# Transformer layer: differential attention, gated recurrence, convolutional gated MLP, two layer norms

A Trainium2 kernel in Tile, and a series of changes to it. Each change is traced through the code, then its result is given.

The kernel splits the fp32 operands of its weight products into a high and a low float32r part and forms each such product from three matmuls in PSUM. A Python loop over `PLAN` emits the projections of x, while a clock advanced by `tick` interleaves attention, recurrence and `split_mix` generators between their matmuls. The out projection and first norm give ys and x1; the up projection then runs four plain tile pairs and forty `Pair` objects that use seven block products each, staged by `step`, and stores the hidden tiles to `hidd`. The down projection runs in chunks of 20, 20 and 4 hidden tiles and ends in the second norm. Rotating slots per tag ("a", "t", "ps", "raw", "whi", "wlo") hold the tiles, and the order between engines comes from tracked reads and writes of those tiles.

## The inputs

The reference program's inputs, by name, type and shape:

~~~text
x: float32 [1, 512, 2048]
w_in: float32 [1, 2048, 5120]
rg_conv_w: float32 [1, 4, 1024]
rg_conv_b: float32 [1, 1024]
rg_gate_a_w: float32 [1, 16, 64, 64]
rg_gate_a_b: float32 [1, 1024]
rg_gate_x_w: float32 [1, 16, 64, 64]
rg_gate_x_b: float32 [1, 1024]
rg_lambda: float32 [1, 1024]
lam_q1: float32 [1, 64]
lam_k1: float32 [1, 64]
lam_q2: float32 [1, 64]
lam_k2: float32 [1, 64]
subln_g: float32 [1, 128]
w_out: float32 [1, 2048, 2048]
ln_mix_g: float32 [1, 2048]
ln_mix_b: float32 [1, 2048]
w_up: float32 [1, 2048, 11264]
ffn_conv_w: float32 [1, 3, 11264]
ffn_conv_b: float32 [1, 11264]
w_down: float32 [1, 5632, 2048]
ln_ffn_g: float32 [1, 2048]
ln_ffn_b: float32 [1, 2048]
~~~

## The kernel

This version passes the check below.

~~~python
import math
from contextlib import ExitStack
import concourse.bass as bass
import concourse.tile as tile
from concourse import mybir
from concourse._compat import with_exitstack
from concourse.bass_utils import run_bass_kernel_spmd as _run
from concourse.masks import make_identity
F32 = mybir.dt.float32
F32R = mybir.dt.float32r
AF = mybir.ActivationFunctionType
ALU = mybir.AluOpType
PSUM = bass.MemoryType.PSUM
P = 128
S = 512
D = 2048
KT = D // P
RG = 1024
RGT = RG // P
H = 8
DH = 64
QB = S // P
DFF = 5632
FT = DFF // P
CHUNKS = [20, 20, 4]
ALPHA = 2.0 ** 0.25
LN_EPS = 1e-5
RMS_EPS = 1e-5
LAM_INIT = 0.8 - 0.6 * math.exp(-0.3 * 0)
NEG = -3.4028234663852886e38
C_CONVW = 0
C_CONVB = C_CONVW + RGT * 4
C_BA = C_CONVB + RGT
C_BX = C_BA + RGT
C_LAM = C_BX + RGT
C_SUB = C_LAM + RGT
C_G1 = C_SUB + 1
C_B1 = C_G1 + KT
C_G2 = C_B1 + KT
C_B2 = C_G2 + KT
C_FW = C_B2 + KT
C_FB = C_FW + 2 * FT * 3
C_LQ = C_FB + 2 * FT
NC_ = C_LQ + 4 * DH
A_BUFS = 62
T_BUFS = 12
RAW_BUFS = 3
RAW_UP = 6
W_BUFS = 3
TK = 0.65
LAG = 5.0
WARM = 7
HALF = S // 2
AHEAD = 5
PLAN = [
    ("v", 0), ("qk", 0), ("x", 0), ("x", 1), ("rec", 0), ("qk", 1), ("g", 0), ("g", 1),
    ("qk", 2), ("x", 2), ("x", 3), ("rec", 1), ("qk", 3), ("g", 2), ("g", 3),
    ("v", 1), ("qk", 4), ("x", 4), ("x", 5), ("rec", 2), ("qk", 5), ("x", 6), ("x", 7),
    ("rec", 3), ("qk", 6), ("qk", 7), ("g", 4), ("g", 5), ("g", 6), ("g", 7),
]
PLAIN = 4
PRODUCTS = ["p1", "p5", "p6", "p2", "p7", "p3", "p4"]
POOL_DT = [2, 5, 8, 11, 14]
DVE_DT = [3, 7, 11, 15]
ORDER = [8, 9, 10, 11, 12, 13, 0, 1, 2, 3, 4, 5, 14, 15, 6, 7]
def f32(ap):
    return ap.bitcast(F32)
@with_exitstack
def trunk_kernel(ctx, tc, xT, w_qkg, w_v, gate_w, w_out0, w_out, w_up0, w_up, w_down, consts, out):
    nc = tc.nc
    const = ctx.enter_context(tc.tile_pool(name="const", bufs=1))
    wp = ctx.enter_context(tc.tile_pool(name="wp", bufs=1))
    act = ctx.enter_context(tc.tile_pool(name="act", bufs=1))
    tmp = ctx.enter_context(tc.tile_pool(name="tmp", bufs=1))
    early = ctx.enter_context(ExitStack())
    rawp = early.enter_context(tc.tile_pool(name="rawp", bufs=1))
    att = early.enter_context(tc.tile_pool(name="att", bufs=1))
    dram = ctx.enter_context(tc.tile_pool(name="dram", bufs=1, space=bass.MemoryType.DRAM))
    psum = ctx.enter_context(tc.tile_pool(name="psum", bufs=1, space=PSUM))
    def bank():
        return psum.tile([P, S], F32, tag="ps", bufs=8, name="ps")
    def a_tile(dt=F32R, name="a"):
        return act.tile([P, S], dt, tag="a", bufs=A_BUFS, name=name)
    def t_tile(dt=F32, name="t"):
        return tmp.tile([P, S], dt, tag="t", bufs=T_BUFS, name=name)
    def small(n, name="sm"):
        return tmp.tile([P, n], F32, tag="sm", bufs=16, name=name, padded_shape=[P, 8])
    def split(src, hi=None, lo=None, mk=a_tile):
        hi = mk(F32R, "hi") if hi is None else hi
        lo = mk(F32R, "lo") if lo is None else lo
        nc.scalar.activation(hi, src, AF.Copy)
        nc.vector.tensor_tensor(lo, src, f32(hi), ALU.subtract)
        return hi, lo
    def mm3(ps, w, x, first, last, onto=False):
        for n, (a, b) in enumerate(((w[0], x[0]), (w[0], x[1]), (w[1], x[0]))):
            nc.tensor.matmul(
                ps, a, b, start=first and n == 0, stop=last and n == 2, skip_group_check=onto
            )
    clock = [0.0]
    side = []
    def spawn(gen, delay):
        side.append([clock[0] + delay, gen])
    def tick(us):
        clock[0] += us
        for task in list(side):
            while task[0] <= clock[0]:
                try:
                    task[0] = clock[0] + next(task[1])
                except StopIteration:
                    side.remove(task)
                    break
    class Weights:
        def __init__(self):
            self.srcs, self.raws, self.parts = [], [], []
            self.pool, self.bufs, self.hold = rawp, RAW_BUFS, False
        def push(self, srcs, keep=False):
            self.srcs.extend((src, keep) for src in srcs)
        def push_tile(self, w, keep=False):
            self.push([w[:, n * 1024 : (n + 1) * 1024] for n in range(2)], keep)
        def raw(self):
            return self.pool.tile([P, 1024], F32, tag="raw", bufs=self.bufs, name="raw")
        def pair(self):
            return [
                wp.tile([P, 1024], F32R, tag=f"w{z}", bufs=W_BUFS, name=f"w{z}") for z in ("hi", "lo")
            ]
        def load(self, upto=RAW_BUFS):
            while self.srcs and len(self.raws) < upto and not self.hold:
                raw = self.raw()
                src, keep = self.srcs.pop(0)
                n = src.shape[-1]
                nc.sync.dma_start(raw[:, :n], src)
                self.raws.append((raw, n, keep))
        def split(self):
            raw, n, keep = self.raws.pop(0)
            halves = []
            if not keep:
                pair = self.pair()
            for i in range(n // 512):
                c = slice(i * 512, (i + 1) * 512)
                to = [None, None] if keep else [z[:, c] for z in pair]
                halves.append(split(raw[:, c], *to))
            self.parts.append(halves)
        def take(self):
            self.load()
            while self.raws and len(self.parts) < 2:
                self.split()
                self.load()
            return self.parts.pop(0)
    W = Weights()
    cst = const.tile([P, NC_], F32, name="cst")
    def col(i, n=1):
        return cst[:, i : i + n]
    ident = const.tile([P, P], F32, name="ident")
    ones = const.tile([P, P], F32, name="ones")
    ones_r = const.tile([P, P], F32R, name="ones_r")
    eps_ln = const.tile([P, 1], F32, name="eps_ln")
    eps_rms = const.tile([P, 1], F32, name="eps_rms")
    ndist = const.tile([P, S + P], F32, name="ndist")
    nlam = const.tile([P, 1], F32, name="nlam")
    subg = const.tile([P, 1], F32, name="subg")
    c8 = const.tile([P, RGT], F32, name="c8")
    nc8 = const.tile([P, RGT], F32, name="nc8")
    def constants():
        make_identity(nc, ident)
        nc.vector.memset(ones, 1.0)
        nc.vector.tensor_copy(ones_r, ones)
        nc.vector.memset(eps_ln, LN_EPS)
        nc.vector.memset(eps_rms, RMS_EPS)
        ndi = t_tile(mybir.dt.int32, "ndi")
        nc.gpsimd.iota(ndi, pattern=[[1, S]], base=-(S - P), channel_multiplier=-1)
        nc.gpsimd.tensor_copy(ndist[:, :S], ndi)
        nc.gpsimd.memset(ndist[:, S:], NEG)
        nc.gpsimd.affine_select(
            out=ndist[:, S - P : S],
            in_=ndist[:, S - P : S],
            compare_op=ALU.is_ge,
            fill=NEG,
            base=0,
            pattern=[[-1, P]],
            channel_multiplier=1,
        )
        lam_p = small(2, "lam_p")
        lprod = t_tile(F32, "lprod")
        for i in range(2):
            o = C_LQ + 2 * i * DH
            nc.vector.tensor_tensor(
                lprod[:, i * DH : (i + 1) * DH], col(o, DH), col(o + DH, DH), ALU.mult
            )
            nc.vector.reduce_sum(
                lam_p[:, i : i + 1], lprod[:, i * DH : (i + 1) * DH], axis=mybir.AxisListType.X
            )
        lam_e = small(2, "lam_e")
        nc.scalar.activation(lam_e, lam_p, AF.Exp)
        nc.vector.tensor_tensor(nlam, lam_e[:, 1:2], lam_e[:, 0:1], ALU.subtract)
        nc.vector.tensor_scalar_add(nlam, nlam, -LAM_INIT)
        nc.vector.tensor_scalar_mul(subg, col(C_SUB), 1.0 - LAM_INIT)
        lam = col(C_LAM, RGT)
        labs = small(RGT, "labs")
        nc.scalar.activation(labs, lam, AF.Abs)
        u = small(RGT, "u")
        nc.scalar.activation(u, labs, AF.Exp, scale=-1.0)
        den = small(RGT, "den")
        nc.vector.tensor_scalar_add(den, u, 2.0)
        nc.vector.reciprocal(den, den)
        s_ = small(RGT, "s")
        nc.vector.tensor_tensor(s_, u, den, ALU.mult)
        s2 = small(RGT, "s2")
        nc.vector.tensor_tensor(s2, s_, s_, ALU.mult)
        poly = small(RGT, "poly")
        nc.vector.memset(poly, 1.0 / 19.0)
        for k in range(17, 0, -2):
            nc.vector.tensor_tensor(poly, poly, s2, ALU.mult)
            nc.vector.tensor_scalar_add(poly, poly, 1.0 / k)
        nc.vector.tensor_tensor(poly, poly, s_, ALU.mult)
        lmin = small(RGT, "lmin")
        nc.vector.tensor_scalar(lmin, lam, 0.0, 8.0, ALU.min, ALU.mult)
        nc.vector.scalar_tensor_tensor(c8, poly, -16.0, lmin, ALU.mult, ALU.add)
        nc.vector.tensor_scalar_mul(nc8, c8, -1.0)
    mix = [None] * KT
    x = [None] * KT
    warm = t_tile(F32R, "warm")
    nc.vector.memset(f32(warm), 0.0)
    wps = bank()
    for _ in range(WARM):
        nc.tensor.matmul(wps, warm[:, :P], warm, start=True, stop=True)
    vt = [None] * QB
    def load_x(kt):
        if kt < KT:
            x[kt] = t_tile(F32, "xraw")
            nc.sync.dma_start(x[kt], xT[kt])
    def v_proj(n):
        pv = [bank() for _ in range(QB)]
        if n == 0:
            load_x(0)
            W.load(1)
            load_x(1)
            W.load(2)
            load_x(2)
            load_x(3)
            W.load(3)
        for unit in range(KT // 2):
            if n == 0:
                x[2 * unit] = split(x[2 * unit])
            parts = W.take()
            if n + unit == 0:
                parts += W.take()
            if n == 0:
                x[2 * unit + 1] = split(x[2 * unit + 1])
                load_x(2 * unit + 4)
                load_x(2 * unit + 5)
            for i in range(2):
                kt = 2 * unit + i
                for tt in range(QB):
                    xs = [z[:, tt * P : (tt + 1) * P] for z in x[kt]]
                    mm3(pv[tt], xs, parts[i], kt == 0, kt == KT - 1)
                tick(4 * TK)
            if n == 0 and unit == 0:
                nc.sync.dma_start(cst, consts)
            if n == 0 and unit == 4:
                constants()
        for tt in range(QB):
            vt[tt] = split(pv[tt])
    def proj():
        ps = bank()
        for half in range(2):
            parts = W.take()
            for kk in range(8):
                kt = half * 8 + kk
                hi, lo = parts[kk // 4]
                c = slice((kk % 4) * P, (kk % 4 + 1) * P)
                mm3(ps, (hi[:, c], lo[:, c]), x[kt], kt == 0, kt == KT - 1)
                if kt < KT - 1:
                    tick(TK)
        return ps
    def attention(h, q, k, v):
        bias = att.tile([P, S + P], F32, tag="bias", bufs=1, name="bias")
        nc.gpsimd.tensor_scalar(
            bias, ndist, float(2.0 ** (-8.0 * (h + 1) / H)), 0.0, ALU.mult, ALU.add
        )
        def scores(qb):
            L = max((qb + 1) * P, 256)
            off = (QB - 1 - qb) * P
            mx = small(2, "mx")
            sc = []
            for c in range(2):
                ps = bank()
                qs = q[c][:, qb * P : (qb + 1) * P]
                nc.tensor.matmul(ps[:, :L], qs, k[c][:, :L], start=True, stop=False)
                nc.tensor.matmul(ps[:, :L], qs, k[2 + c][:, :L], start=False, stop=True)
                s = t_tile(F32, "s")
                nc.vector.tensor_tensor_reduce(
                    s[:, :L], ps[:, :L], bias[:, off : off + L], scale=1.0, scalar=NEG,
                    op0=ALU.add, op1=ALU.max, accum_out=mx[:, c : c + 1],
                )
                sc.append(s)
            nmx = small(2, "nmx")
            nc.vector.tensor_scalar_mul(nmx, mx, -1.0)
            den = small(2, "den")
            for c in range(2):
                nc.scalar.activation(
                    sc[c][:, :L], sc[c][:, :L], AF.Exp, bias=nmx[:, c : c + 1],
                    accum_out=den[:, c : c + 1],
                )
            rec = small(2, "rec")
            nc.vector.reciprocal(rec, den)
            nc.vector.tensor_tensor(rec[:, 1:2], rec[:, 1:2], nlam, ALU.mult)
            L = (qb + 1) * P
            nc.vector.tensor_scalar_mul(sc[0][:, :L], sc[0][:, :L], rec[:, 0:1])
            nc.vector.scalar_tensor_tensor(
                sc[0][:, :L], sc[1][:, :L], rec[:, 1:2], sc[0][:, :L], ALU.mult, ALU.add
            )
            return sc[0]
        def turn(qb, w, wt):
            pt = bank()
            for kb in range(qb + 1):
                nc.tensor.transpose(
                    pt[:, kb * P : (kb + 1) * P], w[:, kb * P : (kb + 1) * P], ident
                )
            src = pt[:, : (qb + 1) * P].rearrange("p (b q) -> p b q", q=P)
            dst = slice((qb % 2) * P, (qb % 2 + 1) * P)
            hi, lo = (z[:, : qb + 1, dst] for z in wt)
            nc.scalar.activation(hi, src, AF.Copy)
            nc.vector.tensor_tensor(lo, src, f32(hi), ALU.subtract)
        def pair(pr):
            n = 2 * (pr + 1)
            return [
                att.tile([P, n, 2 * P], F32R, tag=f"wt{pr}", bufs=2, name="wt") for _ in range(2)
            ]
        def values(po, pr, wt):
            n = 2 * (pr + 1)
            for kb in range(n):
                vs = [z[:, (h % 4) * P : (h % 4 + 1) * P] for z in v[kb]]
                mm3(
                    po[:, pr * 2 * P : (pr + 1) * 2 * P], vs, [z[:, kb, :] for z in wt],
                    kb == 0, kb == n - 1,
                )
        po = None
        prev = scores(0)
        yield LAG
        for pr in range(2):
            wt = pair(pr)
            for z in wt:
                nc.gpsimd.memset(f32(z[:, 2 * pr + 1, :P]), 0.0)
            cur = scores(2 * pr + 1)
            turn(2 * pr, prev, wt)
            yield LAG
            if pr == 0:
                prev = scores(2)
            turn(2 * pr + 1, cur, wt)
            yield LAG
            if pr == 0:
                po = bank()
            values(po, pr, wt)
        sq = t_tile(F32, "sq")
        nc.scalar.activation(sq, po, AF.Square)
        sqs = split(sq, mk=t_tile)
        yield 4.0
        pss = bank()
        for i in range(2):
            nc.tensor.matmul(pss, ones_r, sqs[i], start=i == 0, stop=i == 1)
        rs = t_tile(F32, "rs")
        nc.scalar.activation(rs, pss, AF.Sqrt, scale=1.0 / P, bias=eps_rms)
        nc.vector.reciprocal(rs, rs)
        o = a_tile(F32, "mix")
        nc.vector.scalar_tensor_tensor(o, po, subg, rs, ALU.mult, ALU.mult)
        mix[RGT + h] = o
    def rg_in(j):
        ps = proj()
        uu = t_tile(F32, "uu")
        nc.scalar.activation(
            uu, ps, AF.Identity, scale=col(C_CONVW + 4 * j + 3), bias=col(C_CONVB + j)
        )
        for t in range(1, 4):
            nc.vector.scalar_tensor_tensor(
                uu[:, t:], ps[:, : S - t], col(C_CONVW + 4 * j + 3 - t), uu[:, t:],
                ALU.mult, ALU.add,
            )
        return uu, split(uu, mk=t_tile)
    def recurrence(j0, us, w):
        hi, lo = w
        gates = []
        for i, (uu, s) in enumerate(us):
            for g in range(2):
                c = slice((2 * i + g) * P, (2 * i + g + 1) * P)
                pg = bank()
                mm3(pg, (hi[:, c], lo[:, c]), s, True, True)
                gt = t_tile(F32, "gt")
                nc.scalar.activation(gt, pg, AF.Sigmoid, bias=col((C_BA, C_BX)[g] + j0 + i))
                gates.append(gt)
        ms, as_ = [], []
        for i in range(2):
            j, r = j0 + i, gates[2 * i]
            a = t_tile(F32, "a")
            nc.scalar.activation(a, r, AF.Exp, scale=c8[:, j : j + 1])
            nc.scalar.activation(r, r, AF.Tanh, scale=nc8[:, j : j + 1])
            as_.append(a)
        for i in range(2):
            uu, ig, r, a = us[i][0], gates[2 * i + 1], gates[2 * i], as_[i]
            nc.gpsimd.tensor_tensor(ig, ig, uu, ALU.mult)
            m = t_tile(F32, "m")
            nc.vector.tensor_tensor(m, a, a, ALU.mult)
            nc.vector.scalar_tensor_tensor(m, m, 1.0, r, ALU.add, ALU.mult)
            ms.append(m)
        for m in ms:
            nc.scalar.activation(m, m, AF.Sqrt)
        for i in range(2):
            nc.vector.tensor_tensor(ms[i], ms[i], gates[2 * i + 1], ALU.mult)
            hh = a_tile(F32, "hh")
            nc.vector.tensor_tensor_scan(hh, as_[i], ms[i], 0.0, ALU.mult, ALU.add)
            mix[j0 + i] = hh
        yield 0.0
    def rg_gate(j):
        ps = proj()
        g = t_tile(F32, "gg")
        nc.scalar.activation(g, ps, AF.Gelu_apprx_tanh)
        nc.vector.tensor_tensor(mix[j], mix[j], g, ALU.mult)
    def qk_of(h):
        comp = [slice(0, DH), slice(DH, P)]
        ps = proj()
        q = [a_tile(F32R, "q") for _ in range(2)]
        for c in range(2):
            own, other = comp[c], comp[1 - c]
            nc.scalar.activation(q[c][own], ps[own], AF.Copy, scale=DH**-0.5)
            nc.vector.scalar_tensor_tensor(
                q[c][other], ps[own], DH**-0.5, f32(q[c][own]), ALU.mult, ALU.subtract
            )
        ps = proj()
        k = [a_tile(F32R, "k") for _ in range(4)]
        for c in range(2):
            nc.gpsimd.memset(f32(k[2 + c][comp[1 - c]]), 0.0)
        for c in range(2):
            own, other = comp[c], comp[1 - c]
            split(ps[own], k[c][own], k[2 + c][own])
            nc.scalar.activation(k[c][other], ps[own], AF.Copy)
        spawn(attention(h, q, k, list(vt)), 6.5)
    for kind, i in PLAN:
        if kind == "v":
            if i == 0:
                W.push([w_v[0, 0, :, :512], w_v[0, 0, :, 512:]])
            W.push([w_v[i, u] for u in range(1 - i, KT // 2)])
        elif kind == "rec":
            W.push([gate_w[i]], keep=True)
        else:
            t = {"qk": 2 * i, "x": 2 * H + i, "g": 2 * H + RGT + i}[kind]
            for n in range(2 if kind == "qk" else 1):
                W.push_tile(w_qkg[t + n])
    W.push([w_out0[u] for u in range(KT // 4)])
    for dt in range(KT - 2):
        W.push_tile(w_out[dt], keep=dt == KT - 4)
    W.push([w_up0[u] for u in range(KT // 2)], keep=True)
    for i in range(2, PLAIN):
        for g in range(2):
            W.push_tile(w_up[2 * (i - 2) + g])
    ms = [None] * KT
    def split_mix():
        for i, f in enumerate(ORDER):
            while mix[f] is None:
                yield TK
            ms[i] = split(mix[f])
            yield 2 * TK
    us = {}
    for kind, i in PLAN:
        if kind == "v":
            v_proj(i)
        elif kind == "qk":
            qk_of(i)
        elif kind == "x":
            us[i] = rg_in(i)
        elif kind == "rec":
            spawn(recurrence(2 * i, [us.pop(2 * i), us.pop(2 * i + 1)], W.take()[0]), 4.0)
        else:
            if i == RGT - 2:
                spawn(split_mix(), 0.0)
            rg_gate(i)
        tick(TK)
    class Norm:
        def __init__(self):
            self.zs, self.qs = t_tile(F32, "zs"), t_tile(F32, "qs")
            self.m, self.r = t_tile(F32, "mean"), t_tile(F32, "rstd")
            self.ps = {}
        def shift(self, y):
            pc = bank()
            nc.tensor.matmul(pc, ones, y, start=True, stop=True)
            self.c = t_tile(F32, "shift")
            nc.scalar.activation(self.c, pc, AF.Copy, scale=1.0 / P)
        def add(self, j, y, tok=slice(0, S), eng=nc.gpsimd):
            zs, qs = self.zs[:, tok], self.qs[:, tok]
            if j == 0:
                nc.scalar.activation(qs, y, AF.Square)
                eng.tensor_copy(zs, y)
            else:
                sq = t_tile(F32, "sq")[:, tok]
                nc.scalar.activation(sq, y, AF.Square)
                (nc.vector if j == KT - 2 else eng).tensor_tensor(zs, zs, y, ALU.add)
                eng = nc.vector if j == KT - 2 else nc.gpsimd
                eng.tensor_tensor(qs, qs, sq, ALU.add)
        def sums(self, z, q, tok, first):
            if first:
                self.ps[tok.start] = bank()
            for i, t in enumerate((z, q)):
                nc.tensor.matmul(
                    self.ps[tok.start][:, i * HALF : (i + 1) * HALF], ones, t,
                    start=first and i == 0, stop=not first and i == 1,
                )
        def presum(self, tok):
            self.sums(self.zs[:, tok], self.qs[:, tok], tok, True)
        def last(self, y, tok):
            sq = t_tile(F32, "sq")[:, tok]
            nc.scalar.activation(sq, y, AF.Square)
            self.sums(y, sq, tok, False)
            ps = self.ps.pop(tok.start)
            m, r = self.m[:, tok], self.r[:, tok]
            nc.scalar.activation(r, ps[:, :HALF], AF.Square, scale=1.0 / D)
            nc.vector.tensor_scalar_mul(m, ps[:, :HALF], 1.0 / D)
            nc.vector.scalar_tensor_tensor(r, ps[:, HALF:], 1.0 / D, r, ALU.mult, ALU.subtract)
            nc.scalar.activation(r, r, AF.Sqrt, bias=eps_ln)
            nc.vector.reciprocal(r, r)
        def apply(self, y, tok, sub=nc.vector, mul=nc.vector):
            sub.tensor_tensor(y, y, self.m[:, tok], ALU.subtract)
            mul.tensor_tensor(y, y, self.r[:, tok], ALU.mult)
    halves = [slice(0, HALF), slice(HALF, S)]
    norm = Norm()
    ys, xrs, wl = [], [], []
    def residual(dt, ps):
        y = a_tile(F32, "y")
        nc.vector.scalar_tensor_tensor(y, xrs.pop(0), ALPHA, ps, ALU.mult, ALU.add)
        if dt == 0:
            norm.shift(y)
        nc.vector.tensor_tensor(y, y, norm.c, ALU.subtract)
        ys.append(y)
        norm.add(dt, y)
    for dt in range(KT):
        if dt == 3:
            W.hold = True
        if W.hold and not W.raws:
            assert not side
            early.close()
            W.pool = ctx.enter_context(tc.tile_pool(name="rawu", bufs=1))
            W.bufs, W.hold = RAW_UP, False
            W.load()
        xr = t_tile(F32, "xr")
        nc.sync.dma_start(xr, xT[dt])
        xrs.append(xr)
        if dt == 0:
            continue
        if dt == 1:
            pair = [bank(), bank()]
            for u in range(KT // 4):
                parts = W.take()
                for kk in range(4):
                    i = 4 * u + kk
                    tick(2 * TK)
                    assert ms[i] is not None
                    hi, lo = parts[kk // 2]
                    for o in range(2):
                        c = slice((kk % 2 * 2 + o) * P, (kk % 2 * 2 + o + 1) * P)
                        mm3(pair[o], (hi[:, c], lo[:, c]), ms[i], i == 0, i == KT - 1)
            for o in range(2):
                residual(o, pair[o])
            continue
        if dt >= KT - 2:
            wl.append([W.take(), W.take()])
            ys.append(a_tile(F32, "y"))
            continue
        ps = bank()
        for n in range(2):
            parts = W.take()
            for kk in range(8):
                i = n * 8 + kk
                hi, lo = parts[kk // 4]
                c = slice((kk % 4) * P, (kk % 4 + 1) * P)
                mm3(ps, (hi[:, c], lo[:, c]), ms[i], i == 0, i == KT - 1)
        residual(dt, ps)
    for tok in halves:
        for dt in range(KT - 2, KT):
            ps = bank()
            for i in range(KT):
                hi, lo = wl[dt - KT + 2][i // 8][i % 8 // 4]
                c = slice((i % 4) * P, (i % 4 + 1) * P)
                mm3(ps[:, tok], (hi[:, c], lo[:, c]), [z[:, tok] for z in ms[i]], i == 0, i == KT - 1)
                if dt == KT - 1 and i == 11:
                    norm.presum(tok)
            y = ys[dt][:, tok]
            nc.vector.scalar_tensor_tensor(
                y, xrs[dt - KT + 2][:, tok], ALPHA, ps[:, tok], ALU.mult, ALU.add
            )
            nc.vector.tensor_tensor(y, y, norm.c[:, tok], ALU.subtract)
            if dt < KT - 1:
                norm.add(dt, y, tok)
            else:
                norm.last(y, tok)
    x1 = [[None, None] for _ in range(KT)]
    x1d = dram.tile([KT, P, S], F32, name="x1d")
    hidd = dram.tile([FT, P, S], F32, name="hidd")
    ks = [k for j in range(KT // 2) for k in (j, j + KT // 2)]
    pu = [bank() for _ in range(4)]
    wu = [None] * KT
    def sides(z):
        return z[:, :HALF], z[:, HALF:]
    def up_first(n, tok):
        kt, h = ks[n], int(tok.start > 0)
        if wu[n] is None:
            wu[n : n + 2] = W.take()
        x1[kt][h] = a_tile(F32R, "x1")
        y = ys[kt][:, tok]
        norm.apply(y, tok, nc.gpsimd if h and n > 1 else nc.vector)
        nc.scalar.activation(y, y, AF.Identity, scale=col(C_G1 + kt), bias=col(C_B1 + kt))
        xs = split(y, *sides(x1[kt][h]))
        hi, lo = wu[n]
        for t in range(4):
            c = slice(t * P, (t + 1) * P)
            mm3(pu[t][:, tok], (hi[:, c], lo[:, c]), xs, n + h == 0, n == KT - 1 and h == 1)
        if h and n % 2:
            for k in (ks[n - 1], kt):
                nc.sync.dma_start(x1d[k], ys[k])
    for n in range(KT + AHEAD):
        if n < KT:
            up_first(n, halves[0])
        if n >= AHEAD:
            up_first(n - AHEAD, halves[1])
    form = {}
    def forms(j):
        a, b = ys[j], ys[j + KT // 2]
        sub = nc.gpsimd.tensor_tensor
        t14, t23 = t_tile(F32, "t14"), t_tile(F32, "t23")
        (t1, t4), (t2, t3) = sides(t14), sides(t23)
        (b11, b12), (b21, b22) = sides(a), sides(b)
        sub(t1, b12, b11, ALU.subtract)
        sub(t2, t1, b22, ALU.subtract)
        sub(t4, t2, b21, ALU.add)
        sub(t3, b22, b12, ALU.subtract)
        h14, l14 = a_tile(F32R, "hi"), a_tile(F32R, "lo")
        nc.scalar.activation(h14, t14, AF.Copy, scale=-1.0)
        nc.vector.scalar_tensor_tensor(l14, t14, -1.0, f32(h14), ALU.mult, ALU.subtract)
        h23, l23 = split(t23)
        form["p1", j], form["p2", j] = sides(x1[j][0]), sides(x1[j + KT // 2][0])
        form["p3", j] = sides(x1[j + KT // 2][1])
        form["p5", j], form["p4", j] = zip(sides(h14), sides(l14))
        form["p6", j], form["p7", j] = zip(sides(h23), sides(l23))
    def conv(t, src, ti, *ds):
        for d in ds:
            nc.vector.scalar_tensor_tensor(
                t[:, d:], src[:, : S - d], col(C_FW + 3 * ti + 2 - d), t[:, d:], ALU.mult, ALU.add
            )
    def tap(src, ti):
        t = t_tile(F32, "cv")
        nc.scalar.activation(t, src, AF.Identity, scale=col(C_FW + 3 * ti + 2), bias=col(C_FB + ti))
        return t
    def activate(i, pss):
        g, u = [tap(ps, 2 * i + n) for n, ps in enumerate(pss)]
        conv(g, pss[0], 2 * i, 1, 2)
        conv(u, pss[1], 2 * i + 1, 1, 2)
        nc.scalar.activation(g, g, AF.Gelu_apprx_tanh)
        nc.vector.tensor_tensor(g, g, u, ALU.mult)
        nc.sync.dma_start(hidd[i], g)
    class Pair:
        def __init__(self, i):
            self.i, self.raw, self.w = i, {}, {}
        def load(self, *names):
            for name in names:
                g, n = {"r21": (1, 0), "r22": (1, 1), "r11": (0, 0), "r12": (0, 1)}[name]
                raw = self.raw[name] = W.raw()
                nc.sync.dma_start(raw, w_up[2 * (self.i - 2) + g][:, n * 1024 : (n + 1) * 1024])
        def onto(self, name, src):
            g, n = src
            nc.gpsimd.dma_start(
                self.raw[name], w_up[2 * (self.i - 2) + g][:, n * 1024 : (n + 1) * 1024],
                accum_op=ALU.add,
            )
        def split(self, name, raw):
            self.w[name] = split(self.raw[raw], *W.pair())
        def before(self, at):
            add = nc.vector.tensor_tensor
            if at == -6:
                self.load("r21")
                self.onto("r21", (1, 1))
            elif at == -4:
                self.load("r11", "r12")
            elif at == -2:
                self.split("p1", "r11")
                s2 = self.raw["s2"] = W.raw()
                add(s2, self.raw["r21"], self.raw["r11"], ALU.add)
                self.onto("r11", (1, 0))
            elif at == -1:
                self.split("p5", "r21")
            elif at == 0:
                self.load("r22")
                self.split("p6", "s2")
            elif at == 1:
                self.split("p2", "r12")
            elif at == 2:
                add(self.raw["s2"], self.raw["s2"], self.raw["r12"], ALU.add)
                self.split("p7", "r11")
            elif at == 3:
                self.split("p3", "s2")
            elif at == 4:
                self.split("p4", "r22")
        def product(self, at):
            if at == 0:
                self.x, self.y, self.z = [bank()[:, :HALF] for _ in range(3)]
            name = PRODUCTS[at]
            ps = {"p5": self.y, "p3": self.y, "p2": self.z}.get(name, self.x)
            new = name in ("p1", "p5", "p2")
            hi, lo = self.w.pop(name)
            n = KT // 2
            for j in range(n):
                c = slice(j * P, (j + 1) * P)
                mm3(ps, (hi[:, c], lo[:, c]), form[name, j], new and j == 0, j == n - 1, not new)
        def early(self, at):
            copy, add = nc.scalar.activation, nc.vector.tensor_tensor
            a, b = slice(0, HALF), slice(HALF, S)
            if at == 1:
                self.cg = a_tile(F32, "cg")
                copy(self.cg[:, a], self.x, AF.Copy)
            elif at == 2:
                self.p5 = t_tile(F32, "p5")[:, :HALF]
                copy(self.p5, self.y, AF.Copy)
            elif at == 3:
                copy(self.cg[:, b], self.x, AF.Copy)
            elif at == 4:
                add(self.cg[:, a], self.cg[:, a], self.z, ALU.add)
            elif at == 5:
                self.cu = a_tile(F32, "cu")
                copy(self.cu[:, b], self.x, AF.Copy, scale=-1.0)
            elif at == 6:
                add(self.cg[:, b], self.cg[:, b], self.y, ALU.add)
                add(self.cu[:, b], self.cu[:, b], self.p5, ALU.subtract)
            elif at == 7:
                copy(self.cu[:, a], self.x, AF.Copy, scale=-1.0)
        def late(self, at):
            if at == 6:
                self.g = tap(self.cg, 2 * self.i)
                conv(self.g, self.cg, 2 * self.i, 1)
            elif at == 7:
                conv(self.g, self.cg, 2 * self.i, 2)
                self.u = tap(self.cu, 2 * self.i + 1)
            elif at == 8:
                conv(self.u, self.cu, 2 * self.i + 1, 1)
            elif at == 9:
                nc.scalar.activation(self.g, self.g, AF.Gelu_apprx_tanh)
            elif at == 10:
                conv(self.u, self.cu, 2 * self.i + 1, 2)
            elif at == 11:
                nc.vector.tensor_tensor(self.g, self.g, self.u, ALU.mult)
            elif at == 12:
                nc.sync.dma_start(hidd[self.i], self.g)
    pairs = [Pair(i) for i in range(PLAIN, FT)]
    NP = len(PRODUCTS)
    def step(k, what, *reach):
        for n, pair in enumerate(pairs):
            if k - NP * n in range(*reach):
                getattr(pair, what)(k - NP * n)
    activate(0, pu[:2])
    activate(1, pu[2:])
    j = 0
    for i in range(2, PLAIN):
        pss = []
        for g in range(2):
            ps = bank()
            for half in range(2):
                parts = W.take()
                left = 4 * (PLAIN - i) - 2 * g - half
                if left <= 6:
                    step(-left, "before", -6, 5)
                for kk in range(8):
                    kt = half * 8 + kk
                    hi, lo = parts[kk // 4]
                    c = slice((kk % 4) * P, (kk % 4 + 1) * P)
                    for h, tok in enumerate(halves):
                        mm3(
                            ps[:, tok], (hi[:, c], lo[:, c]), sides(x1[kt][h]),
                            kt + h == 0, kt == KT - 1 and h == 1,
                        )
                forms(j)
                j += 1
            pss.append(ps)
        activate(i, pss)
    W.push([w_down[n] for n in range(sum(CHUNKS[:-1]) * 2)])
    W.push([w_down[n] for n in range(sum(CHUNKS[:-1]) * 2, FT * 2)], keep=True)
    hid = {}
    def ready(upto):
        for i in range(len(hid), min(upto, FT)):
            t = t_tile(F32, "hid")
            nc.sync.dma_start(t, hidd[i])
            hid[i] = split(t)
    last = NP * len(pairs)
    for k in range(last):
        step(k, "early", 1, 8)
        step(k, "before", -6, 5)
        step(k, "late", 6, 13)
        step(k, "product", 0, NP)
        ready({last - 5: 4, last - 3: 12, last - 2: 16}.get(k, 0))
        if k == last - 4:
            W.load()
    for k in range(last, last + 6):
        step(k, "early", 1, 8)
        step(k, "late", 6, 13)
    def down_blocks():
        while True:
            for hi, lo in W.take():
                for n in range(4):
                    c = slice(n * P, (n + 1) * P)
                    yield hi[:, c], lo[:, c]
    acc, wd = [], down_blocks()
    norm2 = Norm()
    at = 0
    for c, n in enumerate(CHUNKS[:-1]):
        ready(at + n)
        for dt in range(KT):
            if c == 0:
                acc.append(a_tile(F32, "acc"))
                nc.sync.dma_start(acc[dt], x1d[dt])
            ps = bank()
            for kk in range(n):
                mm3(ps, next(wd), hid[at + kk], kk == 0, kk == n - 1)
                if dt == KT - 1 and kk:
                    ready(at + n + kk)
            nc.vector.scalar_tensor_tensor(
                acc[dt], acc[dt], 1.0 if c else ALPHA, ps, ALU.mult, ALU.add
            )
            if c == len(CHUNKS) - 2:
                if dt == 3:
                    norm2.shift(acc[0])
                for d in range(4) if dt == 3 else [dt] if dt > 3 else []:
                    nc.gpsimd.tensor_tensor(acc[d], acc[d], norm2.c, ALU.subtract)
        at += n
    CH = CHUNKS[-1]
    ready(FT)
    hs = [hid[FT - CH + k] for k in range(CH)]
    def finish(tok, dp):
        o = t_tile(F32, "o")
        for i in range(2):
            dt = 2 * dp + i
            y = acc[dt][:, tok]
            norm2.apply(y, tok, *[nc.gpsimd if dt in POOL_DT else nc.vector] * 2)
            oi, g, b = o[:, i * HALF : (i + 1) * HALF], col(C_G2 + dt), col(C_B2 + dt)
            if dt in DVE_DT:
                nc.vector.tensor_scalar(oi, y, g, b, ALU.mult, ALU.add)
            else:
                nc.scalar.activation(oi, y, AF.Identity, scale=g, bias=b)
        nc.sync.dma_start(out[:, 2 * dp : 2 * dp + 2, tok], o.rearrange("p (i t) -> p i t", i=2))
    wd = []
    for tok in halves:
        for dt in range(KT):
            if len(wd) <= dt:
                wd.extend(W.take())
            hi, lo = wd[dt]
            ps = bank()[:, tok]
            for kk in range(CH):
                cc = slice(kk * P, (kk + 1) * P)
                mm3(ps, (hi[:, cc], lo[:, cc]), [z[:, tok] for z in hs[kk]], kk == 0, kk == CH - 1)
            if dt == KT - 1:
                norm2.presum(tok)
            y = acc[dt][:, tok]
            nc.vector.tensor_tensor(y, y, ps, ALU.add)
            if dt < KT - 1:
                norm2.add(dt, y, tok, nc.vector)
            else:
                norm2.last(y, tok)
            if tok.start and dt % 2:
                finish(halves[0], dt // 2)
    for dp in range(KT // 2):
        finish(halves[1], dp)
_INS = ["xT", "w_qkg", "w_v", "gate_w", "w_out0", "w_out", "w_up0", "w_up", "w_down", "consts"]
def _layout(inputs):
    import numpy as np
    g = {k: np.asarray(v) for k, v in inputs.items()}
    f = np.float32
    def tiles(w, cols):
        k = w.shape[0] // P
        w = w.reshape(k, P, -1, P)
        return np.ascontiguousarray(w.transpose(2, 1, 0, 3)[cols]).reshape(len(cols), P, k * P)
    a = {}
    a["xT"] = np.ascontiguousarray(g["x"][0].T).reshape(KT, P, S)
    w = g["w_in"][0]
    rgx, rgg = list(range(0, 8)), list(range(8, 16))
    qk = [t for h in range(H) for t in (16 + h, 24 + h)]
    a["w_qkg"] = tiles(w, qk + rgx + rgg)
    wv = w[:, 4096:].reshape(KT // 2, 2, P, 2, 512)
    a["w_v"] = np.ascontiguousarray(wv.transpose(3, 0, 2, 1, 4)).reshape(2, KT // 2, P, 1024)
    gw = np.zeros((RGT // 2, P, 2, 2, P), f)
    for i, n in enumerate(("rg_gate_a_w", "rg_gate_x_w")):
        b = g[n][0].reshape(RGT // 2, 2, 2, 64, 64)
        gw[:, :64, :, i, :64] = b[:, :, 0].transpose(0, 2, 1, 3)
        gw[:, 64:, :, i, 64:] = b[:, :, 1].transpose(0, 2, 1, 3)
    a["gate_w"] = gw.reshape(RGT // 2, P, 4 * P)
    wo = g["w_out"][0].reshape(KT, P, D)[ORDER].reshape(D, D)
    a["w_out"] = tiles(wo, list(range(2, KT)))
    w = wo.reshape(KT // 4, 4, P, KT, P)[:, :, :, :2]
    a["w_out0"] = np.ascontiguousarray(w.transpose(0, 2, 1, 3, 4)).reshape(KT // 4, P, 1024)
    up = [t for i in range(FT) for t in (i, FT + i)]
    a["w_up"] = tiles(g["w_up"][0], up[4:])
    w = g["w_up"][0].reshape(2, KT // 2, P, 2 * FT, P)[:, :, :, up[:4]]
    a["w_up0"] = np.ascontiguousarray(w.transpose(1, 2, 0, 3, 4)).reshape(KT // 2, P, 1024)
    wd = g["w_down"][0].reshape(FT, P, KT, P)
    parts, at = [], 0
    for n in CHUNKS:
        w = wd[at : at + n].transpose(1, 2, 0, 3).reshape(P, -1, 1024)
        parts.append(w.transpose(1, 0, 2))
        at += n
    a["w_down"] = np.ascontiguousarray(np.concatenate(parts))
    c = np.zeros((P, NC_), f)
    def put(at, v):
        c[:, at : at + v.shape[1]] = v
    put(C_CONVW, g["rg_conv_w"][0].reshape(4, RGT, P).transpose(2, 1, 0).reshape(P, -1))
    for at, n in ((C_CONVB, "rg_conv_b"), (C_BA, "rg_gate_a_b"), (C_BX, "rg_gate_x_b"),
                  (C_LAM, "rg_lambda"), (C_SUB, "subln_g"), (C_G1, "ln_mix_g"),
                  (C_B1, "ln_mix_b"), (C_G2, "ln_ffn_g"), (C_B2, "ln_ffn_b")):
        put(at, g[n][0].reshape(-1, P).T)
    fw = g["ffn_conv_w"][0].reshape(3, 2 * FT, P)[:, up]
    put(C_FW, fw.transpose(2, 1, 0).reshape(P, -1))
    put(C_FB, g["ffn_conv_b"][0].reshape(2 * FT, P)[up].T)
    for i, n in enumerate(("lam_q1", "lam_k1", "lam_q2", "lam_k2")):
        put(C_LQ + i * DH, np.broadcast_to(g[n][0], (P, DH)))
    a["consts"] = c
    return a
def build(arrays):
    import concourse.bacc as bacc
    nc = bacc.Bacc("TRN2", target_bir_lowering=False, num_devices=1)
    args = [
        nc.dram_tensor(f"in_{n}", arrays[n].shape, F32, kind="ExternalInput").ap() for n in _INS
    ]
    args.append(nc.dram_tensor("out", (P, KT, S), F32, kind="ExternalOutput").ap())
    with tile.TileContext(nc) as tc:
        trunk_kernel(tc, *args)
    return nc
def kernel(**inputs):
    import numpy as np
    arrays = _layout(inputs)
    nc = build(arrays)
    r = _run(nc, [{f"in_{n}": arrays[n] for n in _INS}], core_ids=[0])
    got = r.results[0]["out"]
    return np.ascontiguousarray(got.transpose(1, 0, 2).reshape(D, S).T)[None]
~~~

## The check

Each version is built for the chip and then run in the instruction-level simulator with its race detector on. The run must end, and the outputs must be finite and agree with the reference within bounds. A version can fail by a data race (a PSUM bank conflict among them), a semaphore race, a deadlock, NaN or inf, wrong values, a read of memory that it has not written, or a refusal by the build. The simulator fills memory that was never written with NaN and refuses most reads of bytes that still belong to an earlier tile. Tile gives a tile its slot at its first write; tiles of one tag take their slots in the order in which the code first writes them, while other ready work may be reordered; a deadlock over slots is found when the kernel is built.

## Change 1, to the kernel above

~~~diff
--- before.py
+++ after.py
@@ -42,10 +42,10 @@
 C_FB = C_FW + 2 * FT * 3
 C_LQ = C_FB + 2 * FT
 NC_ = C_LQ + 4 * DH
-A_BUFS = 62
+A_BUFS = 60
 T_BUFS = 12
 RAW_BUFS = 3
-RAW_UP = 6
+RAW_UP = 5
 W_BUFS = 3
 TK = 0.65
 LAG = 5.0
~~~

This change lowers the slots of tag "a" from 62 to 60 and those of the later "raw" tag from 6 to 5. Two things are to be checked: whether 60 slots let every "a" tile be written without a wait that only later "a" tiles could end, and whether five "raw" slots cover what one Pair still holds when the next Pair's before loads r21, r11 and r12.

When head 6 writes k, tag "a" holds 32 split x tiles, 8 vt, 8 hh, 6 finished mix tiles and 6 q and k tiles: 60. The q and k of head 7 wait for head 6's `scores(3)`, and head 6's mix waits for head 7's; neither call writes an "a" tile. In `split_mix` the fifth split waits for head 7's `values` and later ones at most for the last `proj`; neither writes an "a" tile. Before the first norm ends, 32 ms, 16 ys, 8 kept w_out and 4 w_up0 tiles again make 60. In `forms` two ys tiles are read out before four tiles are written, so 48 grows to 60 at j = 5, and eight x1 tiles end before j = 6. No wait needs a later "a" tile.

At its step 1 a Pair holds r11, r12, s2 and r22, because `self.split("p5", "r21")` at -1 was the last read of r21. The next Pair's r21 makes five. Step 2 ends r12 and r11, and step 3 ends s2, so the next r11 and r12 join r22 and r21: four. Before the first Pair, at -4, two raws of W and r21 stand beside r11 and r12: five.

Verdict: it passes the check.

Result: the version passed the check.

## Change 2, to the kernel above

~~~diff
--- before.py
+++ after.py
@@ -96,6 +96,14 @@
             nc.tensor.matmul(
                 ps, a, b, start=first and n == 0, stop=last and n == 2, skip_group_check=onto
             )
+    def mm2(ps, w, x, first, last, onto=False):
+        n = ps.shape[-1]
+        nc.tensor.matmul(ps, w[1], x[:, :n], start=first, stop=False, skip_group_check=onto)
+        twice = ps.unsqueeze(1).to_broadcast([P, 2, n])
+        nc.tensor.matmul(
+            twice, w[0], x.rearrange("p (z t) -> p z t", z=2), start=False, stop=last,
+            skip_group_check=onto,
+        )
     clock = [0.0]
     side = []
     def spawn(gen, delay):
@@ -629,14 +637,16 @@
         sub(t2, t1, b22, ALU.subtract)
         sub(t4, t2, b21, ALU.add)
         sub(t3, b22, b12, ALU.subtract)
-        h14, l14 = a_tile(F32R, "hi"), a_tile(F32R, "lo")
-        nc.scalar.activation(h14, t14, AF.Copy, scale=-1.0)
-        nc.vector.scalar_tensor_tensor(l14, t14, -1.0, f32(h14), ALU.mult, ALU.subtract)
-        h23, l23 = split(t23)
-        form["p1", j], form["p2", j] = sides(x1[j][0]), sides(x1[j + KT // 2][0])
-        form["p3", j] = sides(x1[j + KT // 2][1])
-        form["p5", j], form["p4", j] = zip(sides(h14), sides(l14))
-        form["p6", j], form["p7", j] = zip(sides(h23), sides(l23))
+        form["p1", j], form["p2", j] = x1[j][0], x1[j + KT // 2][0]
+        form["p3", j] = x1[j + KT // 2][1]
+        for name, t in (("p5", t1), ("p4", t4)):
+            z = form[name, j] = a_tile(F32R, "hl")
+            hi, lo = sides(z)
+            nc.scalar.activation(hi, t, AF.Copy, scale=-1.0)
+            nc.vector.scalar_tensor_tensor(lo, t, -1.0, f32(hi), ALU.mult, ALU.subtract)
+        for name, t in (("p6", t2), ("p7", t3)):
+            form[name, j] = a_tile(F32R, "hl")
+            split(t, *sides(form[name, j]))
     def conv(t, src, ti, *ds):
         for d in ds:
             nc.vector.scalar_tensor_tensor(
@@ -705,7 +715,7 @@
             n = KT // 2
             for j in range(n):
                 c = slice(j * P, (j + 1) * P)
-                mm3(ps, (hi[:, c], lo[:, c]), form[name, j], new and j == 0, j == n - 1, not new)
+                mm2(ps, (hi[:, c], lo[:, c]), form[name, j], new and j == 0, j == n - 1, not new)
         def early(self, at):
             copy, add = nc.scalar.activation, nc.vector.tensor_tensor
             a, b = slice(0, HALF), slice(HALF, S)
~~~

This change stores each form entry as one 512-column tile and computes the products with mm2, whose second matmul writes through an output pattern that names each column twice. Two things are to be checked: whether both passes over twice are added to the partial sum in ps, and whether every form tile, the x1 ones included, holds its high part in the first half and its low part in the second.

In `product` ps has 256 columns, so `twice = ps.unsqueeze(1).to_broadcast([P, 2, n])` lists 512 outputs over 256 elements, with step 0 on the dimension of 2. The rearranged x is 2 × 256 as well, so the widths agree. Column t of ps is written at z = 0 with the high part's term and again at z = 1 with the low part's. The sum needs the second write to find the first one landed. The Trainium skill's page "DMA: Bandwidth & Descriptors" says of a destination that names an element twice that no semaphore wait can go between the two writes of one DMA; one matmul has no room for a wait either. mm3 used a separate matmul for each term. An output that names elements twice has no defined result, and the build refuses it at p1, j = 0.

`split(y, *sides(x1[kt][h]))` puts the high part in the first 256 columns and the low part in the rest. The "hl" tiles are filled through `sides` in the same order. The operands are right; the output pattern alone breaks.

Verdict: the build refuses it.

Result: the version was refused by the build.

~~~text
AssertionError: Matmult output 0 (ps_7265): the access pattern [[512, 128], [0, 2], [1, 256]] ([step, count] pairs, steps in elements) names some elements more than once. No semaphore wait can go between two writes of one instruction, and bass does not define which of them stays (an accumulating DMA loses additions). Name each element once, or split the instruction into several, each waiting for the one before to complete.
  line 801, in trunk_kernel: step(k, "product", 0, NP)
  line 762, in step: getattr(pair, what)(k - NP * n)
  line 718, in product: mm2(ps, (hi[:, c], lo[:, c]), form[name, j], new and j == 0, j == n - 1, not new)
  line 103, in mm2: nc.tensor.matmul(
~~~

## Change 3, to the kernel above

~~~diff
--- before.py
+++ after.py
@@ -42,7 +42,7 @@
 C_FB = C_FW + 2 * FT * 3
 C_LQ = C_FB + 2 * FT
 NC_ = C_LQ + 4 * DH
-A_BUFS = 62
+A_BUFS = 60
 T_BUFS = 12
 RAW_BUFS = 3
 RAW_UP = 6
~~~

This change lowers the slots of tag "a" from 62 to 60. Two things are to be checked: whether the split x tiles, vt, the q and k tiles and mix can share 60 slots in the projection phase without a circular wait, and whether forms can write its tiles while ys and the x1 tiles still hold theirs.

At the k of head 6 the tag holds 32 x tiles, 8 vt, 8 hh, 6 mix and 6 q and k tiles: exactly 60. The code writes k of head 7 31 ticks after head 6 is spawned, 20.15 against 6.5 + 3 × 5.0 for head 6's `scores(3)`. So head 7's six tiles wait for that call, which reads six tiles for the last time and writes no "a" tile. Head 6's mix waits likewise for head 7's `scores(3)`. Each split of `split_mix` adds one net tile; four fit, and the fifth waits for head 7's `values`, which ends the 8 vt tiles and needs no new "a" tile. Later splits wait at most for the last `proj`, which ends the x tiles. Before the first norm ends, 32 ms, 16 ys, 8 kept w_out and 4 w_up0 tiles make 60 again.

Before `forms` there are 16 ys and 32 x1 tiles: 48. The four `sub` steps end two ys tiles before four tiles are written, so j = 5 leaves 60. The next plain half is the last reader of `x1[kt][1]` for kt below 8 and precedes j = 6 in the code, which frees eight. The end is 32 + 24 = 56, and cg and cu add two.

Verdict: it passes the check.

Result: the version passed the check.

## Change 4, to the kernel above

~~~diff
--- before.py
+++ after.py
@@ -259,7 +259,8 @@
             if n == 0 and unit == 4:
                 constants()
         for tt in range(QB):
-            vt[tt] = split(pv[tt])
+            vl = att.tile([P, S], F32R, tag="vl", bufs=6, name="vl")
+            vt[tt] = split(pv[tt], lo=vl)
     def proj():
         ps = bank()
         for half in range(2):
@@ -697,7 +698,7 @@
                 self.split("p4", "r22")
         def product(self, at):
             if at == 0:
-                self.x, self.y, self.z = [bank()[:, :HALF] for _ in range(3)]
+                self.x, self.y, self.z = bank(), bank(), bank()
             name = PRODUCTS[at]
             ps = {"p5": self.y, "p3": self.y, "p2": self.z}.get(name, self.x)
             new = name in ("p1", "p5", "p2")
@@ -787,7 +788,7 @@
     for k in range(last):
         step(k, "early", 1, 8)
         step(k, "before", -6, 5)
-        step(k, "late", 6, 13)
+        step(k, "late", 10, 19)
         step(k, "product", 0, NP)
         ready({last - 5: 4, last - 3: 12, last - 2: 16}.get(k, 0))
         if k == last - 4:
~~~

This change moves the low parts of vt to a six-slot tag "vl" in att, gives self.x, self.y and self.z whole banks, and runs late stages 10 to 18 in the main loop. Two things are to be checked: whether the widths in product and early agree with the form operands and the destinations, and whether each Pair sets self.g and self.u before a late stage reads them.

Every form entry is a pair of 256-column views from `sides`, and `product` still calls mm3, whose three matmuls write `ps` whole. `ps` is now a bank of 512 columns. A matmul's output has one column per moving column, so p1 with j = 0 at k = 0 pairs 512 columns with 256, and the build refuses it. In `early`, `copy(self.cg[:, a], self.x, AF.Copy)` would also put 512 columns into 256, but only at k = 1.

Stage 6 sets self.g and stage 7 sets self.u, while the main loop now admits stages 10 to 18 only. The first Pair would reach `conv(self.u, self.cu, 2 * self.i + 1, 2)` at k = 10 without a self.u; that is ten steps after the product at k = 0.

The six "vl" slots raise att from 14.5 to 26.5 KiB beside 124 of act, 24 of wp, 24.5 of tmp, 12 of rawp and about 7 of const, more than the 208 KiB usable. Pools are placed once the kernel is traced, so the width is met first.

Verdict: the build refuses it.

Result: the version was refused by the build.

~~~text
AssertionError: matmul output free dimension mismatch: expected 256 (rhs free dimension), but got 512
  line 792, in trunk_kernel: step(k, "product", 0, NP)
  line 753, in step: getattr(pair, what)(k - NP * n)
  line 709, in product: mm3(ps, (hi[:, c], lo[:, c]), form[name, j], new and j == 0, j == n - 1, not new)
  line 96, in mm3: nc.tensor.matmul(
~~~

## Change 5, on top of change 1

~~~diff
--- before.py
+++ after.py
@@ -95,6 +95,13 @@
         for n, (a, b) in enumerate(((w[0], x[0]), (w[0], x[1]), (w[1], x[0]))):
             nc.tensor.matmul(
                 ps, a, b, start=first and n == 0, stop=last and n == 2, skip_group_check=onto
+            )
+    def mm2(ps, w, x, first, last, onto=False):
+        n = ps.shape[-1] // 2
+        steps = [(ps, w[0], x), (ps[:, :n], w[1], x[:, :n])]
+        for k, (o, a, b) in enumerate(reversed(steps) if last else steps):
+            nc.tensor.matmul(
+                o, a, b, start=first and k == 0, stop=last and k == 1, skip_group_check=onto
             )
     clock = [0.0]
     side = []
@@ -629,14 +636,16 @@
         sub(t2, t1, b22, ALU.subtract)
         sub(t4, t2, b21, ALU.add)
         sub(t3, b22, b12, ALU.subtract)
-        h14, l14 = a_tile(F32R, "hi"), a_tile(F32R, "lo")
-        nc.scalar.activation(h14, t14, AF.Copy, scale=-1.0)
-        nc.vector.scalar_tensor_tensor(l14, t14, -1.0, f32(h14), ALU.mult, ALU.subtract)
-        h23, l23 = split(t23)
-        form["p1", j], form["p2", j] = sides(x1[j][0]), sides(x1[j + KT // 2][0])
-        form["p3", j] = sides(x1[j + KT // 2][1])
-        form["p5", j], form["p4", j] = zip(sides(h14), sides(l14))
-        form["p6", j], form["p7", j] = zip(sides(h23), sides(l23))
+        form["p1", j], form["p2", j] = x1[j][0], x1[j + KT // 2][0]
+        form["p3", j] = x1[j + KT // 2][1]
+        for name, t in (("p5", t1), ("p4", t4)):
+            z = form[name, j] = a_tile(F32R, "hl")
+            hi, lo = sides(z)
+            nc.scalar.activation(hi, t, AF.Copy, scale=-1.0)
+            nc.vector.scalar_tensor_tensor(lo, t, -1.0, f32(hi), ALU.mult, ALU.subtract)
+        for name, t in (("p6", t2), ("p7", t3)):
+            form[name, j] = a_tile(F32R, "hl")
+            split(t, *sides(form[name, j]))
     def conv(t, src, ti, *ds):
         for d in ds:
             nc.vector.scalar_tensor_tensor(
@@ -697,7 +706,7 @@
                 self.split("p4", "r22")
         def product(self, at):
             if at == 0:
-                self.x, self.y, self.z = [bank()[:, :HALF] for _ in range(3)]
+                self.x, self.y, self.z = bank(), bank(), bank()
             name = PRODUCTS[at]
             ps = {"p5": self.y, "p3": self.y, "p2": self.z}.get(name, self.x)
             new = name in ("p1", "p5", "p2")
@@ -705,44 +714,50 @@
             n = KT // 2
             for j in range(n):
                 c = slice(j * P, (j + 1) * P)
-                mm3(ps, (hi[:, c], lo[:, c]), form[name, j], new and j == 0, j == n - 1, not new)
+                mm2(ps, (hi[:, c], lo[:, c]), form[name, j], new and j == 0, j == n - 1, not new)
         def early(self, at):
+            two = lambda z: z.rearrange("p (z t) -> p z t", z=2)
             copy, add = nc.scalar.activation, nc.vector.tensor_tensor
             a, b = slice(0, HALF), slice(HALF, S)
+            x, y, z = [two(k) for k in (self.x, self.y, self.z)]
             if at == 1:
-                self.cg = a_tile(F32, "cg")
-                copy(self.cg[:, a], self.x, AF.Copy)
+                self.cg = W.pool.tile([P, 2 * S], F32, tag="c", bufs=3, name="cg")
+                self.g2 = two(self.cg)
+                copy(self.g2[:, :, a], x, AF.Copy)
             elif at == 2:
-                self.p5 = t_tile(F32, "p5")[:, :HALF]
-                copy(self.p5, self.y, AF.Copy)
+                self.p5 = two(t_tile(F32, "p5"))
+                copy(self.p5, y, AF.Copy)
             elif at == 3:
-                copy(self.cg[:, b], self.x, AF.Copy)
+                copy(self.g2[:, :, b], x, AF.Copy)
             elif at == 4:
-                add(self.cg[:, a], self.cg[:, a], self.z, ALU.add)
+                add(self.g2[:, :, a], self.g2[:, :, a], z, ALU.add)
             elif at == 5:
-                self.cu = a_tile(F32, "cu")
-                copy(self.cu[:, b], self.x, AF.Copy, scale=-1.0)
+                self.cu = W.pool.tile([P, 2 * S], F32, tag="c", bufs=3, name="cu")
+                self.u2 = two(self.cu)
+                copy(self.u2[:, :, b], x, AF.Copy, scale=-1.0)
             elif at == 6:
-                add(self.cg[:, b], self.cg[:, b], self.y, ALU.add)
-                add(self.cu[:, b], self.cu[:, b], self.p5, ALU.subtract)
+                add(self.g2[:, :, b], self.g2[:, :, b], y, ALU.add)
+                nc.gpsimd.dma_start(self.cg[:, :S], self.cg[:, S:], accum_op=ALU.add)
+                add(self.u2[:, :, b], self.u2[:, :, b], self.p5, ALU.subtract)
             elif at == 7:
-                copy(self.cu[:, a], self.x, AF.Copy, scale=-1.0)
+                copy(self.u2[:, :, a], x, AF.Copy, scale=-1.0)
+                nc.gpsimd.dma_start(self.cu[:, :S], self.cu[:, S:], accum_op=ALU.add)
         def late(self, at):
-            if at == 6:
-                self.g = tap(self.cg, 2 * self.i)
+            if at == 8:
+                self.g = tap(self.cg[:, :S], 2 * self.i)
+            elif at == 9:
                 conv(self.g, self.cg, 2 * self.i, 1)
-            elif at == 7:
+            elif at == 10:
                 conv(self.g, self.cg, 2 * self.i, 2)
-                self.u = tap(self.cu, 2 * self.i + 1)
-            elif at == 8:
+                self.u = tap(self.cu[:, :S], 2 * self.i + 1)
+            elif at == 11:
                 conv(self.u, self.cu, 2 * self.i + 1, 1)
-            elif at == 9:
                 nc.scalar.activation(self.g, self.g, AF.Gelu_apprx_tanh)
-            elif at == 10:
+            elif at == 13:
                 conv(self.u, self.cu, 2 * self.i + 1, 2)
-            elif at == 11:
+            elif at == 14:
                 nc.vector.tensor_tensor(self.g, self.g, self.u, ALU.mult)
-            elif at == 12:
+            elif at == 15:
                 nc.sync.dma_start(hidd[self.i], self.g)
     pairs = [Pair(i) for i in range(PLAIN, FT)]
     NP = len(PRODUCTS)
@@ -787,14 +802,14 @@
     for k in range(last):
         step(k, "early", 1, 8)
         step(k, "before", -6, 5)
-        step(k, "late", 6, 13)
+        step(k, "late", 8, 16)
         step(k, "product", 0, NP)
         ready({last - 5: 4, last - 3: 12, last - 2: 16}.get(k, 0))
         if k == last - 4:
             W.load()
-    for k in range(last, last + 6):
+    for k in range(last, last + 9):
         step(k, "early", 1, 8)
-        step(k, "late", 6, 13)
+        step(k, "late", 8, 16)
     def down_blocks():
         while True:
             for hi, lo in W.take():
~~~

This change computes the products with two-matmul mm2 over whole banks, keeps cg and cu as double-width "c" tiles folded by accumulating DMAs, and moves the late stages to 8 to 15. Two things are to be checked: whether the two halves that mm2 leaves in each bank add up to the full product once folded, and whether three "c" slots cover the cg and cu tiles of overlapping Pairs.

In mm2 ps has 512 columns and n is 256. One matmul streams the whole form tile against w[0]; the other streams the high half against w[1] into `ps[:, :n]`. The first half of the bank holds two of mm3's terms and the second half the third. Only the full-width matmul of j = 0 has start; as the Trainium skill's page "PSUM — Partial Sum Buffer" states, it clears the bank's bits and sets those of the columns it writes, here all 512, so later matmuls add. Every copy, add and subtract in `early` treats both halves alike through `two`. The accumulating DMAs then add `self.cg[:, S:]` after stage 6 and `self.cu[:, S:]` after stage 7, before `tap` reads them at late 8 and 10.

A cg lives from early 1 to late 10 and a cu from early 5 to late 13, and the next Pair is seven steps behind. At step 8 cg, cu and the next cg make three. At 12, with cg ended, cu, the next cg and the next cu make three. cu ends at 13, before the following cg at 15. With five "raw" slots rawu takes 20 + 12 = 32 KiB beside 120 of act, 24 of wp, 24.5 of tmp and about 7 of const, just within the 208 KiB usable.

Verdict: it passes the check.

Result: the version passed the check.

## Change 6, on top of change 3

~~~diff
--- before.py
+++ after.py
@@ -42,7 +42,7 @@
 C_FB = C_FW + 2 * FT * 3
 C_LQ = C_FB + 2 * FT
 NC_ = C_LQ + 4 * DH
-A_BUFS = 60
+A_BUFS = 56
 T_BUFS = 12
 RAW_BUFS = 3
 RAW_UP = 6
@@ -95,6 +95,13 @@
         for n, (a, b) in enumerate(((w[0], x[0]), (w[0], x[1]), (w[1], x[0]))):
             nc.tensor.matmul(
                 ps, a, b, start=first and n == 0, stop=last and n == 2, skip_group_check=onto
+            )
+    def mm2(ps, w, x, first, last, onto=False):
+        n = ps.shape[-1] // 2
+        steps = [(ps, w[0], x), (ps[:, :n], w[1], x[:, :n])]
+        for k, (o, a, b) in enumerate(reversed(steps) if last else steps):
+            nc.tensor.matmul(
+                o, a, b, start=first and k == 0, stop=last and k == 1, skip_group_check=onto
             )
     clock = [0.0]
     side = []
~~~

This change lowers the slots of tag "a" from 60 to 56 and defines mm2 without calling it. Two things are to be checked: whether 56 slots hold the x, vt, q, k and mix tiles of the projection phase without a circular wait, and whether they leave room for cg and cu beside the form tiles and the x1 tiles that all Pairs read.

At the k of head 5 tag "a" has to hold 32 split x tiles, 8 vt tiles, 6 hh, the mix tiles of heads 0 to 4, 2 q and 4 k: 57. The memsets write k[2] and k[3] first and `split` writes k[0]; that fills 56 slots, and k[1] has none.

The second bank of head 5's `scores(0)` needs k[1]. The code writes that bank during `rg_in(6)`, and banks of tag "ps" are first written in code order, so the bank of `rg_in(7)` and all later ones wait behind it. The x tiles therefore keep 32 slots for projections that cannot start. vt waits for `values` of heads 5 to 7, q and k wait for the scores, and hh and mix wait for `split_mix`, whose own "a" tiles come after k[1]. Every holder waits on k[1], so none releases a slot.

At the second place 32 form and 24 x1 tiles fill all 56 until the last Pair, so cg has no slot either; the projection phase stops before that. mm2 is never called.

Verdict: it deadlocks.

Result: the version deadlocked.

~~~text
DeadlockException: Deadlock detected!
Tile wt_3942 (needed by I-3944, InstMemset from kernel.py::350) is waiting for a slot of tag 'wt0' of pool 'att' (bufs=2); all of that tag's slots are held by wt_3445, wt_3446.
Tile bias_3877 (needed by I-3878, InstTensorScalarPtr from kernel.py::284) is waiting for a slot of tag 'bias' (without tag= or offset=, a tile's tag is its name) of pool 'att' (bufs=1); all of that tag's slots are held by bias_3380.
Tile wt_4081 (needed by I-4083, InstMemset from kernel.py::350) is waiting for a slot of tag 'wt1' of pool 'att' (bufs=2); all of that tag's slots are held by wt_3584, wt_3585.
[cut]
~~~

## Change 7, on top of change 5

~~~diff
--- before.py
+++ after.py
@@ -42,10 +42,10 @@
 C_FB = C_FW + 2 * FT * 3
 C_LQ = C_FB + 2 * FT
 NC_ = C_LQ + 4 * DH
-A_BUFS = 60
+A_BUFS = 62
 T_BUFS = 12
 RAW_BUFS = 3
-RAW_UP = 5
+RAW_UP = 6
 W_BUFS = 3
 TK = 0.65
 LAG = 5.0
@@ -807,9 +807,9 @@
         ready({last - 5: 4, last - 3: 12, last - 2: 16}.get(k, 0))
         if k == last - 4:
             W.load()
-    for k in range(last, last + 9):
+    for k in range(last, last + 6):
         step(k, "early", 1, 8)
-        step(k, "late", 8, 16)
+        step(k, "late", 6, 13)
     def down_blocks():
         while True:
             for hi, lo in W.take():
~~~

This change raises A_BUFS to 62 and RAW_UP to 6, and shortens the drain loop to six steps with late stages 6 to 12. Two things are to be checked: whether SBUF holds the larger "a" and "raw" tags beside the "c" tiles, and whether every Pair, the last ones included, still reaches the late stage that stores self.g to hidd before ready loads it.

The pool rawu holds six "raw" slots of 1024 fp32 columns, 24 KiB per partition, and three "c" slots of the same size, 12 KiB: 36 KiB. rawp and att are closed when it opens, but act keeps 62 × 2 = 124 KiB, wp 2 × 3 × 4 = 24, tmp 12 × 2 + 0.5 = 24.5 and const about 7, some 179.5 KiB. The Trainium skill's page "SBUF — State Buffer" gives about 208 KiB usable per partition, so some 28.5 KiB remain. rawu needs 36, and the build cannot place it.

The main loop still runs late stages 8 to 15 and leaves the last Pair at step 6 and the one before it at step 13. The drain takes the last Pair through steps 7 to 12, so its stages 13 to 15 never run. The Pair before is at 14 when k = last, outside range 6 to 12. Neither `hidd[42]` nor `hidd[43]` is stored before `ready` loads it. This second fault would show only in a run, and the pools are placed at the build.

Verdict: the build refuses it.

Result: the version was refused by the build.

~~~text
ValueError: Not enough space for pool "rawu" with 36 kb per partition, max_allocated=0 in MemoryType.SB. There was 28.25 kb per partition left
  Pool allocated at kernel.py:545
  line 945, in kernel: nc = build(arrays)
  line 940, in build: trunk_kernel(tc, *args)
~~~

## Change 8, on top of change 3

~~~diff
--- before.py
+++ after.py
@@ -42,7 +42,7 @@
 C_FB = C_FW + 2 * FT * 3
 C_LQ = C_FB + 2 * FT
 NC_ = C_LQ + 4 * DH
-A_BUFS = 60
+A_BUFS = 58
 T_BUFS = 12
 RAW_BUFS = 3
 RAW_UP = 6
~~~

This change lowers the slots of tag "a" from 60 to 58. Two things are to be checked: whether the projection phase can place its x, vt, q, k and mix tiles in 58 slots without a circular wait, and whether 58 slots hold cg and cu of overlapping Pairs beside the form tiles and the x1 tiles still in use.

At the k of head 6 tag "a" has to hold 32 split x tiles, 8 vt tiles, 8 hh, the mix tiles of heads 0 to 5, 2 q and 4 k: 60. The memsets in `qk_of` write k[2] and k[3] first, and these bring the count to 58. `split(ps[own], k[c][own], k[2 + c][own])` with c = 0 then finds no slot for k[0].

Head 6's `scores(0)` needs k[0] for its first bank. It is due 6.5 after the spawn, inside the first `proj` of `qk_of(7)`, and banks of tag "ps" are first written in code order. The second `proj` of `qk_of(7)` and all of rg_gate 4 to 7 wait behind that bank, so the 32 x tiles are never read out. vt waits for `values` of heads 6 and 7, q and k wait for the scores, and hh and mix wait for `split_mix`, whose "a" tiles come after k[0]. The circle is closed.

At the second place 56 form and x1 tiles leave two slots, and cg and cu need two at a time, so that place holds.

Verdict: it deadlocks.

Result: the version deadlocked.

~~~text
DeadlockException: Deadlock detected!
Tile wt_4207 (needed by I-4209, InstMemset from kernel.py::343) is waiting for a slot of tag 'wt0' of pool 'att' (bufs=2); all of that tag's slots are held by wt_3942, wt_3943.
Tile bias_4141 (needed by I-4142, InstTensorScalarPtr from kernel.py::277) is waiting for a slot of tag 'bias' (without tag= or offset=, a tile's tag is its name) of pool 'att' (bufs=1); all of that tag's slots are held by bias_3877.
Tile wt_4367 (needed by I-4369, InstMemset from kernel.py::343) is waiting for a slot of tag 'wt1' of pool 'att' (bufs=2); all of that tag's slots are held by wt_4081, wt_4082.
[cut]
~~~
